# A change to a kernel

A Trainium2 kernel in raw Bass. Each change is traced through the code before it is run; then its result is given, and at the end why.

## The inputs

From the reference program:

~~~python
D_MODEL = 1024
BATCH = 1
SEQ = 512
DEPTH = 1
ATTN_HEADS = 8
ATTN_KV_HEADS = 2
ATTN_HEAD_DIM = 64
Q_PER_KV = ATTN_HEADS // ATTN_KV_HEADS
WINDOW = 128
ATTN_BLOCK = WINDOW
ATTN_WIDTH = ATTN_HEADS * ATTN_HEAD_DIM
KV_WIDTH = ATTN_KV_HEADS * ATTN_HEAD_DIM
HGRN_HEADS = 4
HGRN_KEY_DIM = 128
HGRN_VAL_DIM = 128
HGRN_WIDTH = HGRN_HEADS * HGRN_VAL_DIM
HGRN_KEY_WIDTH = HGRN_HEADS * HGRN_KEY_DIM
HGRN_CHUNK = 32
MIX_WIDTH = ATTN_WIDTH + HGRN_WIDTH
IN_SPLITS = [ATTN_WIDTH, KV_WIDTH, KV_WIDTH, HGRN_KEY_WIDTH, HGRN_KEY_WIDTH, HGRN_WIDTH, HGRN_WIDTH]
IN_WIDTH = sum(IN_SPLITS)
N_GROUPS = 4
EXPERTS_PER_GROUP = 8
N_EXPERTS = N_GROUPS * EXPERTS_PER_GROUP
TOP_K = 2
EXPERT_FF = D_MODEL // 4
NORM_EPS = 1e-6
NEG_INF = -1e30
CTX_LEN = 256
GRID_W = 64
SGU_WIDTH = 1024
SGU_GROUPS = 8
SGU_GROUP_DIM = SGU_WIDTH // SGU_GROUPS
CHUNK = 128
TINY_DIM = 64
ATTN_BLOCK_2 = 128
ROPE_BASE = 10000.0
NA_HEADS = 16
NA_HEAD_DIM = 32
NA_WIDTH = NA_HEADS * NA_HEAD_DIM
def setup_inputs(seed=0):
    out = dict(first_inputs(seed))
    for name, value in second_inputs(seed + 1).items():
        if name != "x":
            out[name + "_2"] = value
    return out
def setup_inputs(seed=0):
    import zlib
    import numpy as np
    out = dict(_drawn_inputs(seed))
    spreads = {}
    factors = {'ln1_pre': 2.955,
     'ln1_post': 3.207,
     'ln2_post': 13.303,
     'attn_out_norm': 3.31,
     'hgrn_lb': 8.0,
     'hgrn_out_norm': 3.701,
     'b_router_group': 8.0,
     'b_router_expert': 3.698,
     'b_in_2': 15.474,
     'sgu_ln_b_2': 82.647,
     'na_rpb_2': 29.793,
     'attn_sinks': 8.0,
     'ctx_2': 25.84,
     'b_ada_2': 3.023,
     'sgu_ln_g_2': 9.554,
     'sgu_b_s_2': 9.303,
     'c_ctx_2': 6.795,
     'tiny_w_o_2': 3.37,
     'b_router_2': 3.001}
    for name, (base, spread) in spreads.items():
        noise = np.random.default_rng([zlib.crc32(name.encode()), seed]).standard_normal(out[name].shape)
        drawn = base * np.exp(spread * noise) if base else spread * noise
        out[name] = __import__('jax').numpy.asarray(drawn.astype(out[name].dtype))
    for name, factor in factors.items():
        out[name] = (out[name] * factor).astype(out[name].dtype)
    return out
~~~

## The kernel

This version passes the check below. Parts that the changes do not touch are left out, as marked.

~~~python
import concourse.bass as bass
from concourse import mybir
from contextlib import ExitStack
F32 = mybir.dt.float32
F32R = mybir.dt.float32r
BF16 = mybir.dt.bfloat16
I32 = mybir.dt.int32
U32 = mybir.dt.uint32
ALU = mybir.AluOpType
ACT = mybir.ActivationFunctionType
AXX = mybir.AxisListType.X
EPS = 1e-6
NEG = -1e30
# ... lines 14 to 33 left out
class Stage:
# ... lines 35 to 37 left out
    def up(self, who, *key, by=1):
        self.count[who] = self.count.get(who, 0) + by
        if self.book.counting:
            assert key not in self.at, (self.name, key)
            self.at[key] = (who, self.count[who])
        assert self.at[key] == (who, self.count[who])
        return self.book.sem(f"{self.name}_{who}"), by
    def to(self, *key):
        if self.book.counting:
            return None, 0
        who, value = self.at[key]
        return self.book.sem(f"{self.name}_{who}"), value
# ... lines 50 to 52 left out
    def wait_ge(self, sem, value):
        if sem is not None and self.seen.get(id(sem), 0) < value:
            self.eng.wait_ge(sem, value)
            self.seen[id(sem)] = value
class Slot:
    def __init__(self, ring, at, ap, free, name):
        self.ring, self.at, self.ap, self.free, self.name = ring, at, ap, free, name
    def up(self):
        return self.ring.stage.up(f"slot{self.at}", *self.name, by=16)
# ... lines 62 to 71 left out
    def turn(self, stage, key, out, order=None):
        order = self.order if order is None else order
        at = order.pop(0)
        order.append(at)
        free = [st.to(*key) for st, key in self.until[at]]
        self.until[at] = [(stage, out)]
        self.table[(stage.name, key)] = at
        return Slot(self, at, self.bufs[at], free, (stage.name,) + key)
    def of(self, stage, *key):
        at = self.table.get((stage.name, key), 0) if self.book.counting else self.table[(stage.name, key)]
        return Slot(self, at, self.bufs[at], None, (stage.name,) + key)
def cut(ap, k):
    return ap.rearrange("p (a b) -> p a b", a=k)
def bc(ap, shape):
    return ap.broadcast_to(shape)
def build(nc, a, out):
    ctx = ExitStack()
    with ctx:
        book = Book(lambda name: ctx.enter_context(nc.semaphore(name)))
# ... lines 91 to 97 stand in the diff
            if at is None:
                at = top[0]
                top[0] += n
            assert at + n <= ARENA
            return A[:, at:at + n]
# ... lines 103 to 107 left out
        slots = [mem(2048) for _ in range(NS)]
        X = mem(4096)
        HT_AT = top[0]
        HT = mem(4096)
        ACC_AT = top[0]
# ... lines 113 to 118 stand in the diff
        CW = [cut(mem(256), 8) for _ in range(2)]
        ident = mem(128)
        hmask = mem(128)
        scanm = mem(512)
        vec1 = mem(88)
        vec2 = mem(134)
        sinks = mem(8)
        wr1 = mem(8 * 36)
        wr2 = mem(8 * 64)
        br1 = mem(36)
        br2 = mem(64)
        iotas = mem(8)
        rope = mem(256)
        MOD1 = mem(48)
        MOD2 = mem(96)
        MC1 = mem(8)
        MC2 = mem(16)
        small = mem(256)
        W1 = mem(128)
        M1 = mem(128)
        ltri = mem(128)
        eidx = mem(65)
        iota128 = mem(128)
        W2 = mem(256)
        ones = mem(128)
        G1 = mem(8)
        LOW = top[0] = (top[0] + 15) // 16 * 16
        x3, ht3, acc3, scr3 = (cut(v, n) for v, n in ((X, 4), (HT, 8), (ACC, 4), (SCR, 4)))
# ... lines 147 to 149 left out
        nmix, nffn, bada2, binc = vec2[:, 16:24], vec2[:, 24:32], vec2[:, 32:80], vec2[:, 80:126]
# ... lines 151 to 177 left out
        def pe_mm(pe, pairs, o, start=True, stop=True, check=False):
            for i, (l, r) in enumerate(pairs):
                z = pe.matmul(o, l, r, start=start and i == 0, stop=stop and i == len(pairs) - 1, skip_group_check=check)
            return z
# ... lines 182 to 194 left out
        def pe_turn(pe, w, st, tag, k, srcs, out, nt=4):
# ... lines 196 to 206 left out
        def act_hi(act, w, st, i, q, W, n, need=()):
# ... lines 208 to 225 left out
        def pe_feat(pe, w, st, i, q, js, W, H, n=2048):
# ... lines 227 to 239 left out
        def pe_tokm(pe, w, st, i, q, c0, c1, W, H, bias=None, n=2048):
# ... lines 241 to 271 left out
        ADA = [(a["ada1"], MOD1, bada1, 1), (a["ada2"], MOD2, bada2, 2)]
# ... lines 273 to 292 left out
        def pe_ada(pe, w, n):
# ... lines 294 to 298 left out
            for i in range(2):
                s = ring.of(ada, "w", n, i)
                w.wait_ge(*s.landed)
                wv = cut(s.ap, 8)
# ... lines 303 to 326 left out
        def dve_ada(dve, w, n):
            layer, sec, half = PAIRS[n]
            _, MOD, bias, width = ADA[layer]
# ... lines 330 to 335 left out
        def dve_spread(dve, w, st, tag, layer, sec, G, need=()):
# ... lines 337 to 414 left out
        lbm, e0, e1, lb, oml = (small[:, 16 + 4 * i:20 + 4 * i] for i in range(5))
# ... lines 416 to 548 left out
        PP = [cut(SCR[:, 0:2048], 8), cut(SCR[:, 2048:4096], 8)]
# ... lines 550 to 998 left out
        TB = [take(256) for _ in range(2)]
# ... lines 1000 to 1150 left out
        NI = [2]
# ... lines 1152 to 1215 left out
        def pe_gate_half(pe, b, X, wk, ks, s=None):
# ... lines 1217 to 1326 left out
        BX, BG, BY = [0, 1], [3, 4], [6, 7]
# ... lines 1328 to 1487 left out
        def pe_further(pe, w, x, L):
# ... lines 1489 to 1496 left out
            with pe.If(n > 0):
                with pe.Fori(0, n) as i:
# ... lines 1499 to 1505 left out
                    for q, c in ((0, c0), (1, c1)):
# ... lines 1507 to 1511 left out
                        for k in range(4 * q, 4 * q + 4):
                            if x.B == 128:
                                z = pe.matmul(psum[3], XV[:, k, :], c[:, k % 4, :], start=k == 0, stop=k == 7)
                            else:
                                for j in range(2):
                                    z = pe.matmul(psum[3][64 * j:64 * j + 64, 0:256], XV[:, k, :],
                                                  c[:, k % 4, :][:, j * 256:j * 256 + 256], start=k == 0, stop=k == 7,
                                                  tile_position=(0, 64 * j))
# ... lines 1520 to 1526 left out
                    pe.wait_ge(L.sem("w2"), i * 16 + 17)
                    pe.wait_ge(sv, i * L.KV + (LHTE + 1))
                    if x.B == 128:
                        for s in range(2):
                            for j in range(2):
                                for h in range(2):
                                    c = 64 * (s ^ h)
                                    z = pe.matmul(psum[6 + h][c:c + 64, :], T[:, j * 128 + 64 * s:j * 128 + 64 * s + 64],
                                                  c2[:, j, h * 512:h * 512 + 512], start=j == 0, stop=j == 1,
                                                  tile_position=(0, c))
                        z.then_inc(sp_, 1)
                    else:
                        for j in range(2):
                            for h in range(2):
                                z = pe.matmul(psum[6][64 * h:64 * h + 64, :], T[:, 64 * j:64 * j + 64],
                                              c2[:, j, h * 512:h * 512 + 512], start=j == 0, stop=j == 1,
                                              tile_position=(0, 64 * h))
# ... lines 1544 to 1551 left out
        def act_further(act, w, x, L):
# ... lines 1553 to 1555 left out
            sp_, sa, sv, so = L.sem("pe"), L.sem("act"), L.sem("dve"), L.sem("out")
# ... lines 1557 to 1570 left out
        def dve_further(dve, w, x, L):
# ... lines 1572 to 1575 left out
            sp_, sa, sv, so = L.sem("pe"), L.sem("act"), L.sem("dve"), L.sem("out")
# ... lines 1577 to 1668 left out
        ca = stage("ca")
# ... lines 1670 to 1694 left out
        def dve_xa(dve, w):
# ... lines 1696 to 1704 left out
            for t in range(4):
                w.wait_ge(*ca.to("rows", t))
# ... lines 1707 to 1709 left out
        def pool_xa(pool, w):
            w.wait_ge(*hg.to("gated", 3))
            w.wait_ge(*wo.to("g2", "GA"))
# ... lines 1713 to 1717 left out
        nx, nc_, l2 = stage("nx"), stage("nc"), stage("l2")
        at = LOW
        G2, G2c, S2c, S2 = take(8), take(8), take(8), take(8)
        UT = cut(take(4096), 8)
        HC_AT = at
        HC = cut(take(2048), 8)
        TT_AT = at
# ... lines 1725 to 1729 left out
        BIN_AT = at
        BIN = take(1728)
        GB = cut(SCR[:, 0:2048], 2)
        WSQ = cut(SCR[:, 2048:3072], 8)
        TWO = SCR[:, 3072:4096]
        BSR = take(1024)
        free_at = at
        PBUF = [take(768) for _ in range(3)]
        PTB = [cut(take(768), 6) for _ in range(2)]
        PTB2 = [cut(take(768), 6) for _ in range(2)]
        JUNK = take(1024)
# ... lines 1741 to 1750 stand in the diff
            act_norm(act, w, nx, x3, scr3, 4, lambda i: ca.to("x", i))
            act_norm_split(act, w, nx, HP2[0:1])
            w.wait_ge(*l2.to("ctx"))
            w.wait_ge(*nx.to("n", "T", 7))
            w.wait_ge(*nx.to("hlo", 7))
            act_norm(act, w, nc_, CXT, scr3, 2, lambda i: l2.to("ctx"))
            w.wait_ge(*nc_.to("h", 7))
            late = [(BIN[0:1, 0:1216], a["bin_row"][:, 0:1216]), (BIN[0:1, 1216:1728], a["bin_row"][:, 1216:1728]),
                    (GB[:, 0, :], row("sgu_g")), (GB[:, 1, :], row("sgu_b")), (WSQ, a["sgu_w"]), (TWO[0:64, :], a["tiny_w"]),
                    (BSR[0:1, :], a["bs_row"])]
            for i, (dst, src) in enumerate(late):
                act.dma_start(dst, src).then_inc(*l2.up("late", "late", i, by=16))
        def pe_l2(pe, w):
            pe_norm(pe, w, nx, scr3, 4, "full")
            pe_norm(pe, w, nc_, scr3, 2, "h")
# ... lines 1766 to 1771 stand in the diff
            w.wait_ge(*nx.to("Sc"))
            dve_norm_split(dve, w, nx, G2, S2, HP2)
            dve_norm_rows(dve, w, nc_, CXT, scr3, 2)
            dve_norm_cols(dve, w, nc_, G2c, S2c, HC, 2)
        w2 = stage("w2")
        win2 = a["win2"]
        SRC2 = [win2[4 + i] for i in range(4)] + [win2[8][:, 0:1536]] + [win2[i] for i in range(4)]
        SRC2 += [win2[9 + i] for i in range(6)] + [win2[15 + i // 2 + 4 * (i % 2)] for i in range(8)]
        CTX2 = (4, 11, 12, 13, 14)
        NBIAS = [BIN[0:1, 1216 + i * 256:1216 + (i + 1) * 256] for i in range(2)]
        def width2(i):
            return 1536 if i == 4 else 2048
# ... lines 1784 to 1789 stand in the diff
            sp_up(sp, w, 3)
        def sp_up(sp, w, i):
            for name, src, n in (("a", a["wupa"], 2048), ("b", a["wupb"], 1024)):
                s = ring.turn(w2, ("up", name, i), ("up", name, i, 1))
                for f in s.free:
                    w.wait_ge(*f)
                sp.dma_start(s.ap[:, 0:n], src[i]).then_inc(*s.up())
# ... lines 1797 to 1802 left out
        def pe_w2_feat(pe, w, i):
            for q in range(2):
                pe_feat(pe, w, w2, i, q, (0, 1), W2S, HP2).then_inc(*w2.up("pe", "mm", i, q))
        def pe_w2_tokm(pe, w, i, m, bias):
            for q in range(2):
                pe_tokm(pe, w, w2, i, q, 0, m, W2S, HP2, bias, width2(i)).then_inc(*w2.up("pe", "mm", i, q))
        def pe_ctx_tokm(pe, w, i, c0, c1, bias):
            s = ring.of(w2, "w", i)
            w.wait_ge(*s.landed)
            wv = cut(s.ap[:, 0:width2(i)], 8)
            b = banks.turn(w2, ("cv", i), ("cvout", i))
# ... lines 1814 to 1816 left out
            for tt in range(2):
                z = pe_mm(pe, [(HC[:, k, tt * 128:(tt + 1) * 128], wv[:, k, c0:c1]) for k in range(8)] + [(ones[0:1, :], bias)],
                          b.ap[:, tt * m:(tt + 1) * m])
            z.then_inc(*w2.up("pe", "ctx", i))
        def pe_ctx_feat(pe, w, i):
            s = ring.of(w2, "w", i)
            w.wait_ge(*s.landed)
            wv = cut(s.ap, 8)
            for j in range(2):
# ... lines 1826 to 1828 left out
                pe_mm(pe, [(wv[:, k, j * 128:(j + 1) * 128], HC[:, k, :]) for k in range(8)], b.ap[:, 0:256]).then_inc(
                    *w2.up("pe", *(("ctx", i) if j else ("ctx0", i))))
        def pe_v(pe, w):
            w.wait_ge(*nx.to("hlo", 7))
            w.wait_ge(*nc_.to("h", 7))
            w.wait_ge(*l2.to(*L2))
# ... lines 1835 to 1839 left out
            wv = cut(s.ap[:, 0:1536], 8)
# ... lines 1841 to 1843 left out
            pe_mm(pe, [(wv[:, k, 64:128], HC[:, k, :]) for k in range(8)], b.ap[0:64, 0:256]).then_inc(*w2.up("pe", "ctx0", 4))
            pe_ctx_tokm(pe, w, 4, 128, 192, BIN[0:1, 1152:1216])
        def act_v(act, w):
# ... lines 1847 to 1849 left out
            for i in range(5):
                act_hi2(act, w, i + 1)
                if i < 4:
                    w.wait_ge(*w2.to("mm", i, 1))
# ... lines 1854 to 1872 left out
        def dve_rope(dve, w):
            cs = rope[:, 0:128].rearrange("p (t a i) -> p t a i", t=4, a=2)
# ... lines 1875 to 1895 left out
        s1, mu, s2, r2 = (small[:, 4 * i:4 * i + 4] for i in range(4))
# ... lines 1897 to 1937 left out
        stat = [small[:, 64 + 4 * i:68 + 4 * i] for i in range(3)]
        WST = JUNK
        TS, TT_, TO_ = [0, 1, 2, 3], [4, 5, 6], [7]
# ... lines 1941 to 1957 left out
        def pe_ta(pe, w):
# ... lines 1959 to 1963 left out
            for i in range(6):
                if i < 4:
                    b1, b2 = banks.turn(ta, ("s1", i), ("e1", i), TS), banks.turn(ta, ("s2", i), ("e2", i), TS)
# ... lines 1967 to 1971 left out
                if 1 <= i <= 4:
                    k = i - 1
                    b1, b2 = banks.turn(ta, ("t1", k), ("pt1", k), TT_), banks.turn(ta, ("t2", k), ("pt2", k), TT_)
# ... lines 1975 to 1977 left out
                    for c in range(6):
                        bb = b1 if c < 4 else b2
# ... lines 1980 to 1997 left out
        def act_ta(act, w):
# ... lines 1999 to 2003 left out
            for i in range(5):
                if i < 4:
                    P, st = PBUF[i % 3], stat[i % 3]
# ... lines 2007 to 2014 left out
                    act.activation(P, P, ACT.Exp, bias=st[:, 1:2], accum_out=st[:, 2:3]).then_inc(*ta.up("act", "exp", i))
                if i >= 1:
# ... lines 2017 to 2020 left out
                    act.activation(PTB[k % 2][:, 0:4, :], cut(banks.of(ta, "t1", k).ap, 4), ACT.Copy).then_inc(*ta.up("act", "pt1", k))
        def dve_ta(dve, w):
# ... lines 2023 to 2025 left out
            for i in range(6):
                if i < 4:
                    P, st = PBUF[i % 3], stat[i % 3]
                    if i >= 3:
                        w.wait_ge(*ta.to("t", i - 3))
                        w.wait_ge(*ta.to("exp", i - 3))
                    w.wait_ge(*ta.to("s1", i))
                    dve.tensor_scalar(P[:, 0:512], banks.of(ta, "s1", i).ap, 0.125, None, ALU.mult).then_inc(*ta.up("dve", "e1", i))
                    w.wait_ge(*ta.to("e1", i))
                    w.wait_ge(*ta.to("e2", i))
                    dve.tensor_reduce(st[:, 0:1], P, AXX, ALU.max).then_inc(*ta.up("dve", "max", i))
                    w.wait_ge(*ta.to("max", i))
                    dve.tensor_scalar(st[:, 1:2], st[:, 0:1], -1.0, None, ALU.mult).then_inc(*ta.up("dve", "neg", i))
                if 1 <= i <= 4:
# ... lines 2040 to 2043 left out
                    dve.tensor_copy(PTB[k % 2][:, 4:6, :], cut(banks.of(ta, "t2", k).ap[:, 0:256], 2)).then_inc(*ta.up("dve", "pt2", k))
                if i >= 2:
                    k = i - 2
                    st = stat[k % 3]
                    w.wait_ge(*ta.to("exp", k))
                    dve.reciprocal(st[:, 3:4], st[:, 2:3]).then_inc(*ta.up("dve", "inv", k))
                    w.wait_ge(*ta.to("inv", k))
                    w.wait_ge(*ta.to("o", k))
                    dve.tensor_scalar(TO[:, k * 64:(k + 1) * 64], banks.of(ta, "o", k).ap[:, 0:64], st[:, 3:4], None,
# ... lines 2053 to 2055 left out
        sg = stage("sg")
        def pe_sg(pe, w):
            for g in range(8):
                b = banks.turn(sg, ("mm", g), ("oa", g))
# ... lines 2060 to 2063 left out
                cols = slice(g * 128, (g + 1) * 128)
                pe.matmul(cut(b.ap, 4), ones[0:1, :], bc(BSR[0:1, cols].unsqueeze(1), [1, 4, 128]), start=True, stop=False,
                          skip_group_check=True)
                for n in range(4):
                    pe.matmul(b.ap[:, n * 128:(n + 1) * 128], VN[:, n, cols], WST[:, cols], start=False, stop=False,
                              skip_group_check=True)
                w.wait_ge(*ta.to("totT"))
                pe.matmul(b.ap, TWO[0:64, cols], TQ[0:64, :], start=False, stop=True, skip_group_check=True).then_inc(
                    *sg.up("pe", "mm", g))
        def dve_sg(dve, w):
            w.wait_ge(*w2.to("out", 8, 1))
            for g in range(8):
                w.wait_ge(*sg.to("mm", g))
                dve.tensor_tensor(UT[:, g, :], UT[:, g, :], banks.of(sg, "mm", g).ap, ALU.mult).then_inc(*sg.up("dve", "oa", g))
        def pe_qkv(pe, w):
            for i in range(9, 13):
# ... lines 2080 to 2243 stand in the diff
                pe_w2_feat(pe, w, 16 + 2 * i)
                sa, sb = ring.of(w2, "up", "a", i), ring.of(w2, "up", "b", i)
# ... lines 2246 to 2260 stand in the diff
                    act_hi2(act, w, 17 + 2 * i)
                for j in range(2):
                    c = 2 * i + j
                    for q in range(2):
                        w.wait_ge(*w2.to("mm", 15 + 2 * i + q, 1))
                        if c:
                            w.wait_ge(*w2.to("mt", c - 1))
                        act.activation(SG[q], banks.of(w2, "f", 15 + 2 * i + q, j).ap, ACT.Sigmoid,
                                       bias=binc[:, 16 + 8 * q + c:17 + 8 * q + c]).then_inc(
                            *w2.up("act", "out", 15 + 2 * i + q, j))
        def dve_gates(dve, w):
            for i in range(4):
# ... lines 2273 to 2275 left out
                for j in range(2):
                    c = 2 * i + j
                    for q, name in ((0, "a"), (1, "b")):
                        w.wait_ge(*w2.to("out", 15 + 2 * i + q, j))
                        w.wait_ge(*w2.to("up", name, i, j))
# ... lines 2281 to 2287 stand in the diff
        def sp_v2(sp, w):
            for i in (2, 3, 4, 5):
                ring.order.append(i)
                ring.until[i] = [(w2, ("mm", 22, 1))]
            for i in range(4):
# ... lines 2293 to 2306 left out
        w2v = cut(W2, 4)
        def act_v2(act, w):
            w.wait_ge(*v2.to("r", 3, 1))
            act_norm(act, w, n3, x3, scr3, 4, lambda i: v2.to("x", 3, 1))
            w.wait_ge(*n3.to("router"))
# ... lines 2312 to 2318 stand in the diff
            w.wait_ge(*w2.to("up", "b", 3, 1))
            for i in range(4):
                for tp in range(2):
                    o = acc3[:, 2 * tp:2 * tp + 2, i * 256:(i + 1) * 256]
                    xx = x3[:, 2 * tp:2 * tp + 2, i * 256:(i + 1) * 256]
                    w.wait_ge(*v2.to("r", i, tp))
                    dve.tensor_tensor(o, cut(banks.of(v2, "r", i, tp).ap, 2),
                                      bc(GMX[:, i * 256:(i + 1) * 256].unsqueeze(1), [128, 2, 256]), ALU.mult).then_inc(
                        *v2.up("dve", "mix", i, tp))
                    w.wait_ge(*v2.to("mix", i, tp))
                    dve.tensor_tensor(xx, xx, o, ALU.add).then_inc(*v2.up("dve", "x", i, tp))
# ... lines 2330 to 2338 left out
            for t in range(4):
                dve.max(t8[:, t, :], bi[:, t, :]).then_inc(*n3.up("dve", "top", t))
                w.wait_ge(*n3.to("top", t))
# ... lines 2342 to 2347 left out
            dve.tensor_tensor(mk, mk, sc, ALU.mult).then_inc(*n3.up("dve", "scores"))
            w.wait_ge(*n3.to("scores"))
            dve.tensor_reduce(ws, mk, AXX, ALU.add).then_inc(*n3.up("dve", "total"))
            w.wait_ge(*n3.to("total"))
            dve.reciprocal(ws, ws).then_inc(*n3.up("dve", "inv"))
            w.wait_ge(*n3.to("inv"))
# ... lines 2354 to 2363 left out
        def sp_sh(sp, w):
            for q, (src, out_) in enumerate(zip(SH, (("gu", 1, 0), ("gu", 1, 1), ("d", 3, 1)))):
# ... lines 2366 to 2368 left out
                sp.dma_start(s.ap, src).then_inc(*s.up())
            ring.order.remove(s.at)
        def pe_sh_gate(pe, w, j, q):
# ... lines 2372 to 2377 left out
            wv = cut(s.ap, 8)
            pe_mm(pe, [(wv[:, k, j * 128:(j + 1) * 128], ht3[:, k, :]) for k in range(8)], b.ap).then_inc(
# ... lines 2380 to 2569 left out
            dve_na(dve, w)
            dve_gates(dve, w)
            dve_v2(dve, w)
            dve_sh(dve, w)
            dve_xb(dve, w)
# ... lines 2575 to 2581 stand in the diff
            ring.order[:] = range(NS)
            sp_first(sp, w)
            for n in range(4):
                sp_ada(sp, w, n)
            sp_win1(sp, w)
# ... lines 2587 to 2597 left out
        for st in book.stages:
# ... lines 2599 to 2601 left out
        block = ctx.enter_context(nc.Block())
# ... lines 2603 to 2617 left out
def _lay(i):
# ... lines 2619 to 2637 left out
    binc = np.concatenate([cols(bin2[0:1024]), cols(bin2[2240:3264]), cols(bin2[3776:5824]),
# ... lines 2639 to 2655 left out
    inv = (f(10000.0) ** (-np.arange(16, dtype=f) / f(16))).astype(f)
# ... lines 2657 to 2705 left out
    ck = np.arange(64)
# ... lines 2707 to 2709 left out
    nb = np.full((16, 2, 64, 16, 64), f(NEG), f)
# ... lines 2711 to 2728 left out
~~~

## The check

Each version is built for the chip and then run in the instruction-level simulator with its race detector on. The run must end, and the outputs must be finite and agree with the reference within bounds. A version can fail by a data race, a semaphore race, a deadlock, NaN or inf, wrong values, a read of memory that it has not written, or a refusal by the build. The simulator fills memory that was never written with NaN and refuses most reads of bytes that still belong to an earlier tile. The race detector takes semaphore waits and drains, with what follows from them, as order. Queue order serves between TensorE's matmuls and transposes, except in the row-tile case below; on another engine it does not order a compute instruction's write after an earlier compute instruction's read, whatever the distance. It also counts as data races, when nothing orders them, two engines on one PSUM bank and 32-partition quadrant, reads included; two matmuls from different row tiles of one tiling mode into one bank and quadrant; and two Pool instructions in which different Q7 cores both read or both write the same 16 partitions, the cores being counted from each operand's start partition. A wait on an engine's compute instruction covers its earlier compute instructions. Most reads of SBUF or PSUM bytes last written under another tensor's name are refused, padding included.

## Change 1, to the kernel above

~~~diff
--- before.py
+++ after.py
@@ -91,7 +91,8 @@
         ARENA = 53000
         A_AT = (nc.sbuf_base + 63) // 64 * 64
         A = nc.alloc_sbuf_tensor_at("arena", [128, ARENA], F32, offset=A_AT)
-        psum = [ctx.enter_context(nc.psum_tensor(f"ps{i}", [128, 512], F32))[:, :] for i in range(8)]
+        PS = ctx.enter_context(nc.psum_tensor("ps", [128, 4096], F32))[:, :]
+        psum = [PS[:, 512 * i:512 * i + 512] for i in range(8)]
         banks = Ring(book, "bank", psum)
         top = [0]
         def mem(n, at=None):
@@ -113,6 +114,7 @@
         ACC = mem(4096)
         SCR_AT = top[0]
         SCR = mem(4096)
+        GA_AT = top[0]
         GA = mem(1024)
         MSA = mem(1024)
         MS = [MSA[:, 512 * i:512 * i + 512] for i in range(2)]
@@ -1741,10 +1743,15 @@
         TO = take(256)
         NQ = cut(ACC[:, 0:2048], 4)
         NK = cut(ACC[:, 2048:4096], 4)
-        NV = cut(SCR[:, 0:2048], 4)
+        NV_AT = BIN_AT + 512
+        NV = [SCR[:, 512 * i:512 * i + 512] for i in range(4)] + [mem(512, NV_AT + 512 * i) for i in range(4)]
+        VTT = [mem(1024, free_at + 1024 * i) for i in range(2)]
+        BV = small[:, 56:60]
         NKC = cut(SCR[:, 2048:3072], 4)
         NVC = cut(SCR[:, 3072:4096], 2)
         L2 = ("late", 6)
+        RS = 32 ** -0.5
+        BQ, BK = small[:, 48:52], small[:, 52:56]
         def act_l2(act, w):
             w.wait_ge(*ca.to("x", 3))
             act.dma_start(CXT, a["ctx"].rearrange("(t p) d -> p t d", p=128)).then_inc(*l2.up("ctx", "ctx", by=16))
@@ -1766,6 +1773,8 @@
         def dve_l2(dve, w):
             dve_scale_cols(dve, w, nx, "G", 1, 1, 0, nmix, G2)
             dve_scale_cols(dve, w, nx, "Gc", 1, 1, 1, nmix, G2c)
+            dve.tensor_scalar(BQ, binc[:, 8:12], RS, None, ALU.mult).then_inc(*l2.up("dve", "bq"))
+            dve.tensor_scalar(BK, binc[:, 12:16], -1.0, None, ALU.mult).then_inc(*l2.up("dve", "bk"))
             dve.tensor_copy(S2, m2[:, 0:8, 0]).then_inc(*nx.up("dve", "S"))
             dve.tensor_copy(S2c, m2[:, 0:8, 1]).then_inc(*nx.up("dve", "Sc"))
             dve_norm_rows(dve, w, nx, x3, scr3, 4)
@@ -1784,6 +1793,8 @@
         def sp_w2(sp, w):
             ring.order[:] = [0, 1]
             for i in range(23):
+                if i == 18:
+                    sp_na(sp, w)
                 if i >= 18 and i % 2 == 0:
                     sp_up(sp, w, (i - 18) // 2)
                 sp_weight(sp, w, w2, i, SRC2[i], width2(i), ("ctx", i) if i in CTX2 else ("lo", i, 1))
@@ -2080,164 +2091,237 @@
                 pe_w2_feat(pe, w, i)
                 if i >= 11:
                     pe_ctx_feat(pe, w, i)
+                if i == 10:
+                    pe_v_bias(pe, w)
             for i in (13, 14):
-                pe_w2_tokm(pe, w, i, 256, NBIAS[i - 13])
+                pe_w2_feat(pe, w, i)
                 pe_ctx_tokm(pe, w, i, 0, 256, NBIAS[i - 13])
+            for c in range(4):
+                pe_v_turn(pe, w, c)
+        def pe_v_bias(pe, w):
+            b = banks.turn(w2, ("bv",), ("bvout",))
+            for f in b.free:
+                w.wait_ge(*f)
+            w.wait_ge(*l2.to(*L2))
+            for c in range(4):
+                z = pe.matmul(b.ap[:, c:c + 1], BIN[0:1, 1216 + 128 * c:1344 + 128 * c], ones[0:1, 0:1], start=True, stop=True)
+            z.then_inc(*w2.up("pe", "bv"))
+        def pe_v_turn(pe, w, c):
+            i, j = 13 + c // 2, c % 2
+            b0, b1 = banks.turn(w2, ("va", c), ("nva", c)), banks.turn(w2, ("vb", c), ("nvb", c))
+            for f in b0.free + b1.free:
+                w.wait_ge(*f)
+            w.wait_ge(*w2.to("out", i, j))
+            for n in range(8):
+                o = (b0, b1)[n // 4].ap[:, 128 * (n % 4):128 * (n % 4) + 128]
+                z = pe.transpose(o, VTT[c % 2][:, 128 * n:128 * n + 128], ident)
+            z.then_inc(*w2.up("pe", "vt", c))
+        def act_v_tiles(act, w, c):
+            i, j = 13 + c // 2, c % 2
+            src = rows_of(banks.of(w2, "f", i, j).ap)
+            if c == 0:
+                w.wait_ge(*sg.to("oa", 7))
+                w.wait_ge(*w2.to("bvout"))
+            if c >= 2:
+                w.wait_ge(*w2.to("vt", c - 2))
+            out = VTT[c % 2].rearrange("p (n k m) -> p n k m", n=4, k=8)
+            act.activation(out[:, 0:4:3], src.rearrange("p k (n m) -> p n k m", n=2), ACT.Identity, bias=BV[:, c:c + 1]).then_inc(
+                *w2.up("act", "vtile", c))
+            for n in (1, 2):
+                act.activation(out[:, n], window(banks.of(w2, "f", i, j).ap, n), ACT.Identity, bias=BV[:, c:c + 1]).then_inc(
+                    *w2.up("act", *(("vtile1", c) if n == 1 else ("out", i, j))))
+        def act_v_turned(act, w, c):
+            w.wait_ge(*w2.to("vt", c))
+            act.activation(cut(SCR[:, 0:2048], 4)[:, :, 128 * c:128 * c + 128], cut(banks.of(w2, "va", c).ap, 4),
+                           ACT.Copy).then_inc(*w2.up("act", "nva", c))
         def act_qkv(act, w):
             w.wait_ge(*sg.to("mm", 7))
+            w.wait_ge(*l2.to("bk"))
             for i in range(9, 15):
                 act_hi2(act, w, i + 1)
+                w.wait_ge(*w2.to("mm", i, 1))
                 if i >= 13:
+                    for j in range(2):
+                        act_v_tiles(act, w, 2 * (i - 13) + j)
                     continue
-                w.wait_ge(*w2.to("mm", i, 1))
                 for j in range(2):
                     c = (2 * (i - 9) + j) % 4
-                    col = binc[:, 8 + 2 * (i - 9) + j:9 + 2 * (i - 9) + j]
-                    act.activation((NQ if i < 11 else NK)[:, c, :], banks.of(w2, "f", i, j).ap, ACT.Identity, bias=col).then_inc(
-                        *w2.up("act", "out", i, j))
+                    if i < 11:
+                        act.activation(NQ[:, c, :].rearrange("p (j k m) -> p j k m", j=4, k=8),
+                                       rows_of(banks.of(w2, "f", i, j).ap).rearrange("p k (j m) -> p j k m", j=4), ACT.Identity, scale=RS,
+                                       bias=BQ[:, c:c + 1]).then_inc(*w2.up("act", "out", i, j))
+                    else:
+                        act.activation(NK[:, c, :], banks.of(w2, "f", i, j).ap, ACT.Identity,
+                                       bias=binc[:, 12 + c:13 + c]).then_inc(*w2.up("act", "out", i, j))
                 if i >= 11:
                     for j in range(2):
                         c = (2 * (i - 9) + j) % 4
-                        col = binc[:, 8 + 2 * (i - 9) + j:9 + 2 * (i - 9) + j]
                         w.wait_ge(*w2.to(*(("ctx", i) if j else ("ctx0", i))))
-                        act.activation(NKC[:, c, :], banks.of(w2, "ck", i, j).ap[:, 0:256], ACT.Identity, bias=col).then_inc(
+                        act.activation(NKC[:, c, :], banks.of(w2, "ck", i, j).ap[:, 0:256], ACT.Identity, scale=-1.0,
+                                       bias=BK[:, c:c + 1]).then_inc(
                             *w2.up("act", "ckout", i, j))
         def dve_qkv(dve, w):
             w.wait_ge(*sg.to("mm", 7))
             for i in range(9, 15):
                 dve_lo2(dve, w, i + 1)
+                if i == 10:
+                    w.wait_ge(*w2.to("bv"))
+                    dve.tensor_copy(BV, banks.of(w2, "bv").ap[:, 0:4]).then_inc(*w2.up("dve", "bvout"))
                 if i < 13:
                     continue
                 c = slice((i - 13) * 256, (i - 12) * 256)
-                w.wait_ge(*w2.to("mm", i, 1))
-                for tp in range(2):
-                    dve.tensor_copy(NV[:, 2 * tp:2 * tp + 2, c], cut(banks.of(w2, "t", i, tp).ap, 2)).then_inc(
-                        *w2.up("dve", "tout", i, tp))
                 w.wait_ge(*w2.to("ctx", i))
                 dve.tensor_copy(NVC[:, :, c], cut(banks.of(w2, "cv", i).ap, 2)).then_inc(*w2.up("dve", "cvout", i))
+            for c in range(4):
+                w.wait_ge(*w2.to("vt", c))
+                dve.tensor_copy(cut(mem(2048, NV_AT), 4)[:, :, 128 * c:128 * c + 128],
+                                cut(banks.of(w2, "vb", c).ap, 4)).then_inc(*w2.up("dve", "nvb", c))
         na = stage("na")
-        NB = [JUNK, BSR, GA, MSA]
-        QZ = cut(mem(2048, TT_AT), 4)
-        PT8 = PTB + PTB2 + [cut(mem(768, o + 768 * i), 6) for o in (HC_AT, BIN_AT) for i in range(2)]
+        NOFF = (0, 8, 24, 32)
+        NU = 16
+        NBB = [mem(2048, o) for o in (GA_AT, free_at + 2048, free_at + 4096)]
+        NPN = [mem(512, (free_at if i < 4 else BIN_AT - 2048) + 512 * i) for i in range(5)]
+        NPT = [mem(512, HC_AT + 512 * i) for i in range(8)]
+        NRD = [TO[:, 128 * i:128 * i + 128] for i in range(2)]
+        CMIN = [small[:, 32 + 4 * i:36 + 4 * i] for i in range(2)]
+        LEAST = [small[:, 40 + i:41 + i] for i in range(8)]
         OBT = NQ
-        NI = 64
-        NS_, NT_, NO_ = [0, 1, 2, 3], [4, 5, 6], [7]
-        RS = 32 ** -0.5
-        def item(i):
-            c, t, r = i // 16, i // 4 % 4, i % 4
-            return c, t, r, 4 * c + r
-        def pool_na(pool, w):
-            w.wait_ge(*sg.to("mm", 7))
+        NS_, NT_, NO_ = [0, 1, 2, 3], [4, 5], [6, 7]
+        def rows_of(v):
+            return v.rearrange("p (k m) -> p k m", k=8)
+        def window(v, j):
+            return rows_of(v)[:, :, NOFF[j]:NOFF[j] + 32]
+        def sp_na(sp, w):
             w.wait_ge(*sg.to("oa", 7))
-            pool.memset(QZ, 0.0).then_inc(*na.up("pool", "zero"))
-            w.wait_ge(*na.to("zero"))
-            for h in range(16):
-                c, r = h // 4, h % 4
-                rs = slice(32 * r, 32 * r + 32)
-                if h >= 4:
-                    w.wait_ge(*na.to("e1", 16 * (c - 1) + 12 + r))
-                    w.wait_ge(*na.to("s2", 16 * (c - 1) + 12 + r))
-                else:
-                    w.wait_ge(*w2.to("cvout", 14))
-                    w.wait_ge(*w2.to("out", 10, 1))
-                pool.dma_start(NB[r], a["nabias"][h]).then_inc(*na.up(f"nb{r}", "nb", h, by=16))
-                pool.tensor_copy(QZ[rs, r, :], NQ[rs, c, :]).then_inc(*na.up("pool", "qz", h))
+            w.wait_ge(*ca.to("x", 3))
+            for u in range(NU):
+                c, j = u // 4, u % 4
+                if u >= 3:
+                    w.wait_ge(*na.to("least", 4 * (u - 3) + 3))
+                for r in range(8):
+                    src = a["nabias"][4 * c:4 * c + 4, 16 * j:16 * j + 16, (7 - r) * 64:(7 - r) * 64 + 512]
+                    sp.dma_start(cut(NBB[u % 3][16 * r:16 * r + 16, :], 4), src.rearrange("h q m -> q h m")).then_inc(
+                        *na.up(f"bias{u % 3}", "bias", u, r, by=16))
+        def pe_na_scores(pe, w, u):
+            c, j = u // 4, u % 4
+            q = NQ[:, c, 128 * j:128 * j + 128]
+            k = window(NK[:, c, :], j)
+            bs = [banks.turn(na, ("s", u, r), ("exp", 4 * u + r), NS_) for r in range(4)]
+            for b in bs:
+                for f in b.free:
+                    w.wait_ge(*f)
+            for r in range(4):
+                h = slice(32 * r, 32 * r + 32)
+                pe.matmul(bs[r].ap[:, 256:512], q[h], NKC[h, c, :], start=True, stop=True, tile_position=(32 * r, 0),
+                          skip_group_check=True)
+            for r in range(4):
+                h = slice(32 * r, 32 * r + 32)
+                pe.matmul(cut(bs[r].ap[:, 0:256], 8), q[h], k[h], start=True, stop=True, tile_position=(32 * r, 0),
+                          skip_group_check=True).then_inc(*na.up("pe", "scores", u, r))
+        def pe_na_turn(pe, w, u, r):
+            i = 4 * u + r
+            b = banks.turn(na, ("t", i), ("pt", i), NT_)
+            for f in b.free:
+                w.wait_ge(*f)
+            w.wait_ge(*na.to("exp", i))
+            for t in range(4):
+                z = pe.transpose(b.ap[:, t * 128:(t + 1) * 128], NPN[i % 5][:, t * 128:(t + 1) * 128], ident)
+            z.then_inc(*na.up("pe", "t", i))
+        def pe_na_out(pe, w, u):
+            c, j = u // 4, u % 4
+            b = banks.turn(na, ("o", u), ("out", u), NO_)
+            for f in b.free:
+                w.wait_ge(*f)
+            for r in range(4):
+                w.wait_ge(*na.to("pt", 4 * u + r))
+            for half in range(2):
+                for t in range(4):
+                    for r in range(4):
+                        h = slice(128 * c + 32 * r, 128 * c + 32 * r + 32)
+                        v = ones[:, 0:32] if half else (NV[2 * j + t][:, h] if t < 2 else NVC[:, t - 2, h])
+                        z = pe.matmul(b.ap[32 * r:32 * r + 32, 128 * half:128 * half + 128], v,
+                                      NPT[(4 * u + r) % 8][:, 128 * t:128 * t + 128], start=t == 0, stop=t == 3,
+                                      skip_group_check=True, tile_position=(0, 32 * r))
+            z.then_inc(*na.up("pe", "o", u))
         def pe_na(pe, w):
-            NS_[:], NT_[:], NO_[:] = [0, 1, 2, 3], [4, 5, 6], [7]
+            NS_[:], NT_[:], NO_[:] = [0, 1, 2, 3], [4, 5], [6, 7]
             w.wait_ge(*w2.to("ckout", 12, 1))
             w.wait_ge(*w2.to("cvout", 14))
-            for i in range(NI + 3):
-                if i < NI:
-                    c, t, r, h = item(i)
-                    b1, b2 = banks.turn(na, ("s1", i), ("e1", i), NS_), banks.turn(na, ("s2", i), ("e2", i), NS_)
-                    for f in b1.free + b2.free:
-                        w.wait_ge(*f)
-                    w.wait_ge(*na.to("qz", h))
-                    q = QZ[:, r, t * 128:(t + 1) * 128]
-                    pe.matmul(b1.ap, q, NK[:, c, :], start=True, stop=True).then_inc(*na.up("pe", "s1", i))
-                    pe.matmul(b2.ap[:, 0:256], q, NKC[:, c, :], start=True, stop=True).then_inc(*na.up("pe", "s2", i))
-                if i >= 6 and (i - 6) % 4 == 0:
-                    pe_na_out(pe, w, (i - 6) // 4)
-                if 0 <= i - 2 < NI:
-                    k = i - 2
-                    b1, b2 = banks.turn(na, ("t1", k), ("pt1", k), NT_), banks.turn(na, ("t2", k), ("pt2", k), NT_)
-                    for f in b1.free + b2.free:
-                        w.wait_ge(*f)
-                    w.wait_ge(*na.to("p", k))
-                    for cc in range(6):
-                        bb = b1 if cc < 4 else b2
-                        z = pe.transpose(bb.ap[:, cc % 4 * 128:(cc % 4 + 1) * 128], PBUF[k % 3][:, cc * 128:(cc + 1) * 128], ident)
-                    z.then_inc(*na.up("pe", "t", k))
-        def pe_na_out(pe, w, m):
-            c, t = m // 4, m % 4
-            b = banks.turn(na, ("o", c), ("ob", c), NO_) if t == 0 else banks.of(na, "o", c)
-            if t == 0:
-                for f in b.free:
-                    w.wait_ge(*f)
-            w.wait_ge(*na.to("pt2", 4 * m + 3))
-            for k in range(6):
-                for r in range(4):
-                    cs = slice(128 * c + 32 * r, 128 * c + 32 * r + 32)
-                    z = pe.matmul(b.ap[32 * r:32 * r + 32, t * 128:(t + 1) * 128],
-                                  NV[:, k, cs] if k < 4 else NVC[:, k - 4, cs], PT8[(4 * m + r) % 8][:, k, :],
-                                  start=k == 0, stop=k == 5, tile_position=(0, 32 * r))
-            z.then_inc(*na.up("pe", "o", m))
+            w.wait_ge(*w2.to("nvb", 3))
+            w.wait_ge(*w2.to("nva", 3))
+            for u in range(NU + 2):
+                if 1 <= u <= NU:
+                    for r in range(3):
+                        pe_na_turn(pe, w, u - 1, r)
+                if u >= 2:
+                    pe_na_out(pe, w, u - 2)
+                if u < NU:
+                    pe_na_scores(pe, w, u)
+                if 1 <= u <= NU:
+                    pe_na_turn(pe, w, u - 1, 3)
         def act_na(act, w):
-            for i in range(NI + 3):
-                if i < NI:
-                    P, st = PBUF[i % 3], stat[i % 3]
-                    if i >= 3:
-                        w.wait_ge(*na.to("t", i - 3))
-                    w.wait_ge(*na.to("s2", i))
-                    act.activation(P[:, 512:768], banks.of(na, "s2", i).ap[:, 0:256], ACT.Copy, scale=RS).then_inc(
-                        *na.up("act", "e2", i))
-                    w.wait_ge(*na.to("neg", i))
-                    act.activation(P, P, ACT.Exp, bias=st[:, 1:2], accum_out=st[:, 2:3]).then_inc(*na.up("act", "exp", i))
-                if i >= 6 and (i - 6) % 4 == 0:
-                    act_na_out(act, w, (i - 6) // 4)
-                if 0 <= i - 2 < NI:
-                    k = i - 2
-                    w.wait_ge(*na.to("t", k))
-                    if k >= 8:
-                        w.wait_ge(*na.to("o", (k - 8) // 4))
-                    else:
-                        w.wait_ge(*w2.to("ctx", 14))
-                    T = PT8[k % 8]
-                    act.activation(T[:, 0:4, :], cut(banks.of(na, "t1", k).ap, 4), ACT.Copy).then_inc(*na.up("act", "pt1", k))
-                    act.activation(T[:, 4:6, :], cut(banks.of(na, "t2", k).ap[:, 0:256], 2), ACT.Copy).then_inc(
-                        *na.up("act", "pt2", k))
-        def act_na_out(act, w, m):
-            c, t = m // 4, m % 4
-            if t == 3:
-                w.wait_ge(*na.to("o", m))
-                w.wait_ge(*na.to("qz", 4 * c + 3))
-                act.activation(OBT[:, c, :], banks.of(na, "o", c).ap, ACT.Copy).then_inc(*na.up("act", "ob", c))
+            w.wait_ge(*w2.to("vt", 3))
+            for c in range(4):
+                act_v_turned(act, w, c)
+            for u in range(NU + 1):
+                if u:
+                    for r in range(3):
+                        act_na_turned(act, w, 4 * (u - 1) + r)
+                if u < NU:
+                    for r in range(4):
+                        i = 4 * u + r
+                        w.wait_ge(*na.to("least", i))
+                        if i >= 5:
+                            w.wait_ge(*na.to("t", i - 5))
+                        act.activation(NPN[i % 5], banks.of(na, "s", u, r).ap, ACT.Exp, scale=-1.0, bias=LEAST[i % 8]).then_inc(
+                            *na.up("act", "exp", i))
+        def act_na_turned(act, w, i):
+            w.wait_ge(*na.to("t", i))
+            if i >= 8:
+                w.wait_ge(*na.to("o", i // 4 - 2))
+            act.activation(NPT[i % 8], banks.of(na, "t", i).ap, ACT.Copy).then_inc(*na.up("act", "pt", i))
         def dve_na(dve, w):
-            for i in range(NI + 1):
-                if i < NI:
-                    c, t, r, h = item(i)
-                    P, st = PBUF[i % 3], stat[i % 3]
-                    if i >= 3:
-                        w.wait_ge(*na.to("t", i - 3))
-                    w.wait_ge(*na.to("s1", i))
-                    w.wait_ge(*na.to("nb", h))
-                    bias = NB[r][:, (7 - 2 * t) * 64:(7 - 2 * t) * 64 + 512]
-                    dve.scalar_tensor_tensor(P[:, 0:512], banks.of(na, "s1", i).ap, RS, bias, ALU.mult, ALU.add).then_inc(
-                        *na.up("dve", "e1", i))
-                    w.wait_ge(*na.to("e1", i))
-                    w.wait_ge(*na.to("e2", i))
-                    dve.tensor_reduce(st[:, 0:1], P, AXX, ALU.max).then_inc(*na.up("dve", "max", i))
-                    w.wait_ge(*na.to("max", i))
-                    dve.tensor_scalar(st[:, 1:2], st[:, 0:1], -1.0, None, ALU.mult).then_inc(*na.up("dve", "neg", i))
-                if i:
-                    k = i - 1
-                    P, st = PBUF[k % 3], stat[k % 3]
-                    w.wait_ge(*na.to("exp", k))
-                    dve.reciprocal(st[:, 3:4], st[:, 2:3]).then_inc(*na.up("dve", "inv", k))
-                    w.wait_ge(*na.to("inv", k))
-                    dve.tensor_scalar(P, P, st[:, 3:4], None, ALU.mult).then_inc(*na.up("dve", "p", k))
+            w.wait_ge(*w2.to("ctx", 14))
+            for u in range(NU + 2):
+                if u < NU:
+                    j = u % 4
+                    w.wait_ge(*na.to("scores", u, 3))
+                    if u >= 2:
+                        w.wait_ge(*na.to("least", 4 * (u - 2) + 3))
+                    dve.tensor_reduce(CMIN[u % 2], cut(PS[:, 0:2048], 4)[:, :, 256:512], AXX, ALU.min).then_inc(
+                        *na.up("dve", "cmin", u))
+                    w.wait_ge(*na.to("cmin", u))
+                    for r in range(4):
+                        i = 4 * u + r
+                        w.wait_ge(*na.to("bias", u, 7))
+                        if i >= 8:
+                            w.wait_ge(*na.to("exp", i - 8))
+                        s = cut(banks.of(na, "s", u, r).ap[:, 0:256], 8)
+                        bias = window(NBB[u % 3][:, 512 * r:512 * r + 512], j)
+                        dve.tensor_tensor_reduce(s, s, bias, -1.0, CMIN[u % 2][:, r:r + 1], ALU.add, ALU.min,
+                                                 LEAST[i % 8]).then_inc(*na.up("dve", "least", i))
+                if 1 <= u <= NU:
+                    i = 4 * (u - 1) + 3
+                    w.wait_ge(*na.to("t", i))
+                    if i >= 8:
+                        w.wait_ge(*na.to("o", i // 4 - 2))
+                    dve.tensor_copy(NPT[i % 8], banks.of(na, "t", i).ap).then_inc(*na.up("dve", "pt", i))
+                if u >= 2:
+                    dve_na_out(dve, w, u - 2)
+        def dve_na_out(dve, w, u):
+            c, j = u // 4, u % 4
+            w.wait_ge(*na.to("o", u))
+            o = banks.of(na, "o", u).ap
+            if u >= 2:
+                w.wait_ge(*na.to("out", u - 2))
+            dve.reciprocal(NRD[u % 2], o[:, 128:256]).then_inc(*na.up("dve", "inv", u))
+            w.wait_ge(*na.to("inv", u))
+            dve.tensor_tensor(OBT[:, c, 128 * j:128 * j + 128], o[:, 0:128], NRD[u % 2], ALU.mult).then_inc(
+                *na.up("dve", "out", u))
         MT = cut(SCR, 8)
         SG = [JUNK[:, 0:512], JUNK[:, 512:1024]]
+        def natural(k):
+            return OBT[:, k, :].rearrange("p (j k m) -> p k j m", j=4, k=8)
         def pe_gates(pe, w):
             for i in range(4):
                 pe_w2_feat(pe, w, 15 + 2 * i)
@@ -2246,15 +2330,15 @@
                 wa, wb = cut(sa.ap, 8), cut(sb.ap[:, 0:1024], 4)
                 for j in range(2):
                     js = slice(j * 128, (j + 1) * 128)
-                    for name, s, wv, R, n, need in (("a", sa, wa, UT, 8, sg.to("oa", 7)), ("b", sb, wb, OBT, 4, na.to("ob", 3))):
+                    for name, s, wv, R, n, need in (("a", sa, wa, lambda k: UT[:, k, :], 8, sg.to("oa", 7)), ("b", sb, wb, natural, 4, na.to("out", NU - 1))):
                         b = banks.turn(w2, ("u" + name, i, j), ("m" + name, i, j))
                         for f in b.free:
                             w.wait_ge(*f)
                         w.wait_ge(*s.landed)
                         w.wait_ge(*need)
-                        pe_mm(pe, [(wv[:, k, js], R[:, k, :]) for k in range(n)], b.ap).then_inc(*w2.up("pe", "up", name, i, j))
+                        pe_mm(pe, [(wv[:, k, js], R(k)) for k in range(n)], b.ap).then_inc(*w2.up("pe", "up", name, i, j))
         def act_gates(act, w):
-            w.wait_ge(*na.to("e1", NI - 1))
+            w.wait_ge(*na.to("least", 4 * NU - 1))
             for i in range(4):
                 act_hi2(act, w, 16 + 2 * i)
                 if i < 3:
@@ -2281,7 +2365,7 @@
                         dve.tensor_tensor(SG[q], SG[q], banks.of(w2, "u" + name, i, j).ap, ALU.mult).then_inc(
                             *w2.up("dve", "m" + name, i, j))
                     w.wait_ge(*w2.to("mb", i, j))
-                    w.wait_ge(*na.to("o", 15))
+                    w.wait_ge(*na.to("o", NU - 1))
                     dve.tensor_tensor(MT[:, c, :], SG[0], SG[1], ALU.add).then_inc(*w2.up("dve", "mt", c))
         v2, n3 = stage("v2"), stage("n3")
         GMX, GFF = (mem(1024, free_at + 1024 * n) for n in range(2))
@@ -2312,7 +2396,7 @@
             act.activation(sc, cut(banks.of(n3, "router").ap[:, 0:256], 4), ACT.Sigmoid).then_inc(*n3.up("act", "sc"))
             act_token_major(act, w, n3, H2)
         def dve_v2(dve, w):
-            w.wait_ge(*na.to("t", NI - 1))
+            w.wait_ge(*na.to("o", NU - 1))
             dve_spread(dve, w, v2, "gm", 1, 2, GMX)
             dve_spread(dve, w, v2, "gf", 1, 5, GFF)
             w.wait_ge(*v2.to("gm", "G", 1))
@@ -2575,7 +2659,6 @@
         def pool_program(pool):
             w = Waits(pool)
             pool_xa(pool, w)
-            pool_na(pool, w)
             pool_xb(pool, w)
         def sp_program(sp):
             w = Waits(sp)
~~~

### Trace

1. Hunks in order.
- a. `psum`: eight tensors become slices of one `PS` [128,4096].
- b. `GA_AT` recorded.
- c. `NV` becomes eight 512-wide views (SCR 0:2048, `NV_AT`=BIN_AT+512); new `VTT`, `BV`, `BQ`, `BK`; `RS` moved here.
- d. `dve_l2` writes `BQ`, `BK`; `l2_dve` counts "bq", "bk".
- e. `sp_w2` calls `sp_na` at i=18.
- f. qkv: V goes through `pe_feat`, `pe_v_bias`, `pe_v_turn`, `act_v_tiles`; NQ permuted; NKC negated.
- g. `na` rewritten: `NBB`, `NPN`, `NPT`, `NRD`, `CMIN`, `LEAST`, semaphores `bias0..2`, banks 0-3, 4-5, 6-7.
- h. `natural`, and new waits in gates and `dve_v2`.
- i. `pool_na` removed.

2. Layout. From free_at=F: PBUF F..2304, PTB ..3840, PTB2 ..5376, JUNK ..6400, TO ..6656. `VTT` and `NPN[0..3]` are F..F+2048, `NBB[1]` F+2048..4096, `NBB[2]` F+4096..6144, overlapping JUNK (WST, SG). `NPN[4]` = BIN_AT-2048+2048 = BIN 0:512. `NV[4..7]` = BIN_AT+512..2560, covering BIN[0,1216:1728] and BSR 0:832. `NPT` = HC plus 2048 words from TT_AT. All of these are views of "arena", so no tensor name changes. Growth is nil.

3. Does "nvb" overwrite BIN before its readers finish? The readers are `pe_v_bias` and `pe_ctx_tokm(14)`. The copy waits on ("vt",c), a later PE count, which covers both. BSR's reader `pe_sg` is covered the same way.

4. `pe_v_bias`. It writes `b.ap[:, c:c+1]` with K=1, M=128, N=1 fp32, each with `start=True`. The Trainium skill, "PSUM — Partial Sum Buffer", states that a first matmul clears bits, not data, so columns 0..3 all survive. `BV` is copied after ("bv") and read after "bvout".

5. Bank ring, assuming order rotation b0..b7 from i=9.
- i=9: b0,b1. i=10: b2,b3. bv: b4.
- i=11: f b5,b6, ck b7,b0. i=12: f b1,b2, ck b3,b4.
- i=13: f b5,b6, cv b7. i=14: f b0,b1, cv b2.
- va0/vb0 b3,b4; va1/vb1 b5,b6; va2/vb2 b7,b0; va3/vb3 b1,b2.

va3 needs ("out",14,1), which `act_v_tiles(3)` gives after ("vt",1). No va bank is reused before "nva", which ACT gives only after ("vt",3). vb2 needs ("out",14,0), given after ("vt",0). No cycle forms. The bodies of `pe_feat` and `pe_ctx_feat` are left out.

6. SP order. `sp_na` at i=18 waits on ("least", 4(u-3)+3), up to least 51. Weights 15-17 come before it, and weight 17's slot waits on ("lo",15,1), given in `dve_qkv` at i=14. ACT and DVE need weight 15 inside qkv, which is already issued. `act_gates` needs 16 and 17 only after na. The na stage needs nothing from SP beyond the biases, so this chain resolves.

7. `sp_na` writes against earlier readers. ("oa",7) follows ("mm",7), which covers the WST reads and follows "totT". That covers the PBUF and PTB users of `ta`, whose lines are partly left out. GA's readers up to `dve_xa` are answered by `ca.to("x", 3)`; the later ones, in `dve_l2` and `act_l2`, by `sg.to("oa", 7)`.
- Semaphore `bias0`: u=0 gives 8×16=128, and the wait is for all 128.
- u=3 issues only after least 3, which follows that wait.
- Later, SG in JUNK waits on least 63, and GMX waits on ("o",15).

8. V tiles. `out[:, 0:4:3]` is [p,2,8,32]. `src` "(n m)" with n=2 gives columns 0:32 and 32:64, equal to NOFF 0 and 32. n=1,2 use 8 and 24. Eight transposes give tile n = window n//2, half n%2. `pe_na_out` reads `NV[2j+t]`, which is b0 for 0..3 and b1 for 4..7, and the indices match. VTT reuse waits on ("vt",c-2). `NPN[0]` overwrites VTT after ("vt",3). SCR 0:2048 (GB) is rewritten after `act_qkv`'s wait on sg ("mm",7).

9. Scores. Four row tiles each write their own bank 0..3. After the reset `NS_[:]`, four turns restore the order, so bank r matches `cut(PS[:, 0:2048], 4)`.
- The four-bank reduce waits on ("scores",u,3). Those scores waited on exp of u-1, so ACT is off those banks.
- Does that wait cover rows 0..2 across row tiles? The check says a wait on an engine's compute instruction covers its earlier compute ones.
- Bank r's next writer is the same row tile 32r.
- Transposes use banks 4-5. The first scores follow full-array writes to banks 0-3, which are ordered by `b.free` (nva/nvb).
- ACT reads bank r while DVE writes bank r+1, so the banks differ.

10. Signs. `tensor_tensor_reduce` with scale -1 gives s = -(s+bias), with its minimum seeded by CMIN. The context scores are already negated through NKC. Exp(-x+least) has an exponent ≤ 0. q carries RS with BQ = RS·b. The denominator comes from `ones[:, 0:32]`. half=1 restarts bits after half=0 has stopped, in disjoint columns. CMIN reuse waits on least(u-2), and LEAST reuse waits on exp(i-8).

11. na loop, u=1. PE turns items 0,1,2 (banks 4,5,4; item 2 waits on ACT pt0), then scores(1), then turn 3 (bank 5, pt1). ACT at u=1 does pt0..2, then exp4 (after t... none, i<5), then exp5 after t0. Exp8 needs t3, issued after scores(1). Middle trip: ACT pt(4(u-1)) waits on o(u-3), issued in the previous PE trip. `pe_na_out(u-2)` needs DVE pt(4(u-2)+3) from DVE trip u-1, which follows cmin(u-1) with scores(u-1) already issued. Last trip: u=16 copies item 63 and u=17 does out(15). The bank for o(u) waits on out(u-2), given in DVE trip u, which comes before PE trip u+2. `NPT[0..3]` overwrite HC. ACT is ordered through ("vt",3), and DVE waits on ("ctx",14). OBT overwrites q(u) after o(u), which follows scores(u).

12. Bias values. The destination partition is 16r+q, where r is the query row, with slice (7-r)·64, and 16j:16j+16 selects the query columns. This matches NQ's (j,k,m) order. The old code indexed `nabias[h]` as [128,1024] with slice (7-2t)·64. Lines 2711 show shape (16,2,64,16,64), so partitions 0..63 are row parity 0 with slice (7-row)·64. The new read is the same formula with parity 0, and 960 ≤ 1024. The fill lines are left out. Do the windows hold the keys? With a 16-wide clamped window, j=1 (columns 16..31) needs 8..38 ⊂ 8..39. j=2 needs 24..54 ⊂ 24..55. j=0 needs ≤ 22, and j=3 needs ≥ 40. The window width is not printed.

13. `natural(k)` is a 3-D moving operand that restores (k,j,m) token order, with 512 columns. The Trainium skill, "VectorE: DVE Perf Modes", limits only SBUF input pairs. `dve_na_out` has one PSUM tensor input, as has the `tensor_tensor_reduce`.

14. Weighing. No fault follows from the printed lines. The riskiest new access is the four-bank `tensor_reduce` over `PS`, closed by `w.wait_ge(*na.to("scores", u, 3))` together with the scores' waits on exp. Next is the bias DMA into PBUF/JUNK, closed by `sg.to("oa", 7)`. The residual risk is a race through left-out lines or a builder limit on new operands. The forecast is a pass.

Verdict before the run: it passes the check (chance of passing: 62 in 100).

### Result

The version passed the check. It also gave the right result on a Trainium2 chip.

## Why change 1 passed

A near version failed with a data race:

~~~text
PsumBankConflict: PSUM bank conflict (core 0): DVE READ(ps) and the earlier PE WRITE(ps) both use PSUM bank 0, partitions 0-31, and nothing orders them: the earlier instruction is PE instruction #4110 and engine DVE is only synchronized with PE instructions through #4109.
Prior Instruction I-4893 :  PE Matmult out=[dt.float32@ps_set:[[4096, 128], [1, 256]]] in=[dt.float32@arena_49_set+22528:[[53000, 32], [64, 8], [1, 32]], dt.float32@arena_49_set+20480:[[53000, 32], [1, 128]]] start_tensor_calc=True stop_tensor_calc=True tile_size=(32, 128) tile_position=(0, 0)  update:S[na_pe]++1
[cut]
~~~

From that version to this one (the hunks that bear on the fault; 4 others are left out):

~~~diff
--- before.py
+++ after.py
@@ -2214,9 +2214,9 @@
                 h = slice(32 * r, 32 * r + 32)
                 pe.matmul(bs[r].ap[:, 256:512], q[h], NKC[h, c, :], start=True, stop=True, tile_position=(32 * r, 0),
-                          skip_group_check=True).then_inc(*na.up("pe", "ctx", u, r))
+                          skip_group_check=True)
             for r in range(4):
                 h = slice(32 * r, 32 * r + 32)
                 pe.matmul(cut(bs[r].ap[:, 0:256], 8), q[h], k[h], start=True, stop=True, tile_position=(32 * r, 0),
-                          skip_group_check=True).then_inc(*na.up("pe", "window", u, r))
+                          skip_group_check=True).then_inc(*na.up("pe", "scores", u, r))
         def pe_na_turn(pe, w, u, r):
             i = 4 * u + r
@@ -2289,5 +2286,5 @@
                 if u < NU:
                     j = u % 4
-                    w.wait_ge(*na.to("ctx", u, 3))
+                    w.wait_ge(*na.to("scores", u, 3))
                     if u >= 2:
                         w.wait_ge(*na.to("least", 4 * (u - 2) + 3))
@@ -2297,5 +2294,4 @@
                     for r in range(4):
                         i = 4 * u + r
-                        w.wait_ge(*na.to("window", u, r))
                         w.wait_ge(*na.to("bias", u, 7))
                         if i >= 8:
~~~

The riskiest access is the four-bank read in `dve_na`, `dve.tensor_reduce(CMIN[u % 2], cut(PS[:, 0:2048], 4)[:, :, 256:512], ...)`. TensorE writes each of banks 0 to 3 twice per trip: context scores into `256:512`, then window scores into `0:256`. The line that keeps the read safe is `w.wait_ge(*na.to("scores", u, 3))`. That count sits on the last of the eight matmuls, and by the check's rule a wait on it covers the other seven.

The near version waited on `("ctx", u, 3)`, the fourth matmul, and its `("window", u, r)` wait came only after the reduce. In the message, PE #4110 (I-4893) has `tile_position=(0, 0)`, 256 output columns and a `[64, 8], [1, 32]` operand, so it is the window matmul of `r` = 0. DVE was synchronized only through #4109, the instruction just before it, which fits the last context matmul. The DVE instruction is cut from the message and is likely the reduce.

The deciding rule is that two engines may not use one bank and quadrant unordered, even on disjoint columns. The message applies this rule. The Trainium skill, "PSUM — Partial Sum Buffer", agrees: disjoint columns collide on trn2, raising an error and mostly giving readers wrong data. The near version on a chip is not run; this version gave the right result there.

The trace in hindsight. Step 9 decided it: the reduce waits on `("scores", u, 3)`, and step 14 ranked that access first.

Steps 12 and 13 each state something false. Step 12, "Lines 2711 show shape": that line is left out, and the shape stands in the printed `nb = np.full(...)`. Step 13, "limits only SBUF input pairs": that page also warns that same-engine read-after-write needs a semaphore, and the one-PSUM-input rule is on the PSUM page.

Step 5 says that the body of `pe_ctx_feat` is left out, but all except three of its lines are printed. Step 3 omits other readers, among them `NBIAS[0]` and `BIN[0:1, 1152:1216]`; the same wait covers both. Step 7 omits `MSA` under `NBB[0]`.

Steps 5, 6 and 7 rested on left-out lines, and step 12 guessed the window width. The result settles the builder, race and value doubts for these inputs.

To carry over. When a Vector instruction reads part of a PSUM bank while TensorE fills other columns of that bank, check that its wait covers the last matmul into that bank and quadrant, not only the last one into the columns being read.
